# A change to a kernel

A Trainium2 kernel in raw Bass. Each change is traced through the code before it is run; then its result is given, and at the end why.

## The inputs

From the reference program:

~~~python
D_MODEL = 1024
BATCH = 1
SEQ = 256
DEPTH = 1
N_MEM = 256
MEM_HEADS = 4
MEM_HEAD_DIM = 128
MEM_WIDTH = MEM_HEADS * MEM_HEAD_DIM
GDN_HEADS = 4
GDN_HEAD_DIM = 128
GDN_WIDTH = GDN_HEADS * GDN_HEAD_DIM
GDN_CONV = 4
GDN_CHUNK = 64
CONV_WIDTH = 512
SHORT_CONV = 3
N_BRANCH = 3
N_EXPERTS = 32
TOP_K = 4
D_FF_EXPERT = 1024
SWIGLU_LIMIT = 7.0
SWIGLU_ALPHA = 1.702
MOE_BLOCK = 256
LN_EPS = 1e-5
RMS_EPS = 1e-6
DEEPNORM_ALPHA = (2 * DEPTH) ** 0.25
DEEPNORM_BETA = (8 * DEPTH) ** -0.25
IN_SPLIT_SIZES = (3 * GDN_WIDTH, GDN_HEADS, GDN_HEADS, GDN_WIDTH,
                  CONV_WIDTH, CONV_WIDTH, CONV_WIDTH, MEM_WIDTH, N_BRANCH * D_MODEL)
D_IN_PROJ = 3 * GDN_WIDTH + 2 * GDN_HEADS + GDN_WIDTH + 3 * CONV_WIDTH + MEM_WIDTH + N_BRANCH * D_MODEL
kernel_name = 'hybrid_gdn_shortconv_memxattn_moe_deepnorm'
_drawn_inputs = setup_inputs
def setup_inputs(seed: int = 0) -> dict:
    key = jax.random.key(seed)
    ks = jax.random.split(key, 24)
    f32 = jnp.float32
    L = DEPTH
    def nrm(k, shape, scale):
        return jax.random.normal(k, shape, f32) * scale
    dt = jnp.exp(jax.random.uniform(ks[7], (L, GDN_HEADS), f32, float(np.log(1e-3)), float(np.log(1e-1))))
    return {
        'x': nrm(ks[0], (BATCH, SEQ, D_MODEL), 1.0),
        'mem': nrm(ks[1], (BATCH, N_MEM, D_MODEL), 1.0),
        'ln0_g': 1.0 + nrm(ks[2], (D_MODEL,), 0.02),
        'ln0_b': nrm(ks[3], (D_MODEL,), 0.02),
        'w_in': nrm(ks[4], (L, D_MODEL, D_IN_PROJ), D_MODEL ** -0.5),
        'conv_qkv': nrm(ks[5], (L, GDN_CONV, 3 * GDN_WIDTH), GDN_CONV ** -0.5),
        'conv_mix': nrm(ks[6], (L, SHORT_CONV, CONV_WIDTH), SHORT_CONV ** -0.5),
        'a_log': jnp.log(jax.random.uniform(ks[8], (L, GDN_HEADS), f32, 1.0, 16.0)),
        'dt_bias': dt + jnp.log(-jnp.expm1(-dt)),
        'gdn_norm': 1.0 + nrm(ks[9], (L, GDN_HEAD_DIM), 0.02),
        'w_mem_kv': nrm(ks[10], (L, D_MODEL, 2 * MEM_WIDTH), D_MODEL ** -0.5),
        'w_br': nrm(ks[11], (L, N_BRANCH, GDN_WIDTH, D_MODEL), GDN_WIDTH ** -0.5),
        'w_o': nrm(ks[12], (L, D_MODEL, D_MODEL), DEEPNORM_BETA * D_MODEL ** -0.5),
        'ln1_g': 1.0 + nrm(ks[13], (L, D_MODEL), 0.02),
        'ln1_b': nrm(ks[14], (L, D_MODEL), 0.02),
        'w_router': nrm(ks[15], (L, D_MODEL, N_EXPERTS), D_MODEL ** -0.5),
        'b_router': nrm(ks[16], (L, N_EXPERTS), 0.01),
        'w_gate_up': nrm(ks[17], (L, N_EXPERTS, D_MODEL, 2 * D_FF_EXPERT), D_MODEL ** -0.5),
        'b_gate_up': nrm(ks[18], (L, N_EXPERTS, 2 * D_FF_EXPERT), 0.01),
        'w_down': nrm(ks[19], (L, N_EXPERTS, D_FF_EXPERT, D_MODEL), DEEPNORM_BETA * D_FF_EXPERT ** -0.5),
        'b_down': nrm(ks[20], (L, N_EXPERTS, D_MODEL), 0.01),
        'ln2_g': 1.0 + nrm(ks[21], (L, D_MODEL), 0.02),
        'ln2_b': nrm(ks[22], (L, D_MODEL), 0.02),
    }
def setup_inputs(seed=0):
    import zlib
    import numpy as np
    out = dict(_drawn_inputs(seed))
    spreads = {}
    factors = {'gdn_norm': 4.293,
     'b_router': 2.933,
     'b_gate_up': 8.0,
     'b_down': 8.0,
     'ln2_g': 2.751,
     'ln2_b': 2.828}
    for name, (base, spread) in spreads.items():
        noise = np.random.default_rng([zlib.crc32(name.encode()), seed]).standard_normal(out[name].shape)
        drawn = base * np.exp(spread * noise) if base else spread * noise
        out[name] = __import__('jax').numpy.asarray(drawn.astype(out[name].dtype))
    for name, factor in factors.items():
        out[name] = (out[name] * factor).astype(out[name].dtype)
    return out
~~~

## The kernel

This version passes the check below. Parts that the changes do not touch are left out, as marked.

~~~python
from contextlib import ExitStack
import concourse.bass as bass
from concourse import mybir
F32 = mybir.dt.float32
F32R = mybir.dt.float32r
I32 = mybir.dt.int32
U32 = mybir.dt.uint32
BF16 = mybir.dt.bfloat16
ALU = mybir.AluOpType
ACT = mybir.ActivationFunctionType
AX = mybir.AxisListType
P = 128
D = 1024
T = 256
NT = T // P
KD = D // P
H = 4
DH = 128
W = H * DH
NMEM = 256
CHUNK = 64
NPB = NT * H
# ... lines 23 to 29 left out
SLOT = 4096
RAW = 3
PIECE = SLOT // 4
SPLITS = 3
# ... lines 34 to 40 left out
RMS_EPS = 1e-6
ALPHA = 2 ** 0.25
LIMIT = 7.0
SWIGLU_ALPHA = 1.702
NOT_HERE = 1000.0
BIG = 1e30
C_QKV, C_AB = 0, 3 * W
C_Z = C_AB + 2 * H
C_XC, C_GB, C_GC, C_QM = C_Z + W, C_Z + 2 * W, C_Z + 3 * W, C_Z + 4 * W
C_GL = C_Z + 5 * W
# ... lines 51 to 63 stand in the diff
    + ["olen", "onorm"]
)
def mixer_schedule():
    order = [("memT", 0), ("prep", 0), ("memT", 1), ("prep", 1), ("memT", 2), ("memT", 3)]
    order += [("ln stats", t) for t in range(NT)] + [("prep", 2), ("prep", 3)] + [("ln root", t) for t in range(NT)]
# ... lines 69 to 87 stand in the diff
        order += [attention.pop(0)]
        order += [("g", s) for s in g[:2 if len(g) > KD - n else 1]]
        g = g[2 if len(g) > KD - n else 1:]
    assert not g and not attention
    for b in (2, 1, 0):
        order += [("gate", b, n) for n in range(KD)] if b < 2 else []
        for n in range(KD):
            order += [("br", b, n)]
            if b == 0:
                order += [("sum hi", n)] + ([("sum", n - 1)] if n else [])
            if b == 2:
                order += {0: [("g", "olen")], 3: [("g", "onorm")]}.get(n, [])
        order += [("sum", KD - 1)] if b == 0 else []
        order += [("ya", 0)] if b == 2 else []
    order += [("wo", 0, t) for t in range(NT)]
    order += [("wo", 1, 0), ("ln", 1, 0), ("wo", 1, 1), ("ln", 1, 1), ("x1T", 0, 0), ("x1T", 0, 1)]
    order += [("x1T", 1, 0), ("x1T", 1, 1), ("logits", 0), ("logits", 1)]
    order += [("rank", 0)]
# ... lines 106 to 108 left out
    for s in order:
# ... lines 110 to 127 left out
def hybrid_layer(nc, x, mem, ln0_g, ln0_b, w_in, conv_qkv, conv_mix, a_log, dt_bias, gdn_norm,
                 w_mem_kv, w_br, w_o, ln1_g, ln1_b, w_router, b_router, w_gate_up, b_gate_up,
                 w_down, b_down, ln2_g, ln2_b, out):
    with ExitStack() as ctx:
        def sb(name, shape, dt=F32, scope=ctx):
            return scope.enter_context(nc.sbuf_tensor(name, shape, dt))
        def sem(name):
            return ctx.enter_context(nc.semaphore(name))
# ... lines 136 to 138 left out
        ROW_B, N_ROWS = ROW_G + KD, ROW_G + 2 * KD
        ps = [ctx.enter_context(nc.psum_tensor(f"bank{n}", [P, 512], F32)) for n in range(8)]
        class Space:
            def __init__(self, tensor, size):
                self.tensor, self.size, self.used = tensor, size, 0
            def at(self, start, *shape):
# ... lines 145 to 152 left out
            def new(self, *shape):
                a, n = self.at(self.used, *shape), 1
                for k in shape:
                    n *= k
                self.used += n
                return a
        hx = sb("hx", [P, NT, D])
        raw01 = sb("raw", [P, 2, SLOT])
        ident = sb("ident", [P, P])
        ones = sb("ones", [P, P])
        before = sb("before", [P, P])
# ... lines 164 to 167 left out
        tiny = Space(sb("tiny", [P, 172]), 172)
        ln_stats = [[tiny.new(6) for _ in range(2)] for _ in range(NT)]
        ln_mv, ln_std, ln_rstd = tiny.new(NT, 2), tiny.new(NT), tiny.new(NT)
        eps_ln, eps_rms = tiny.new(1), tiny.new(1)
        pre_g, beta = tiny.new(NT, H), tiny.new(NT, H)
        gb_o = tiny.used
        t_a, t_b, t_c = tiny.new(NT, H), tiny.new(NT, H), tiny.new(NT, H)
        gb_cols = tiny.at(gb_o, 2, KD)
# ... lines 176 to 186 stand in the diff
        raw = [raw01[:, 0, :], raw01[:, 1, :], e.new(SLOT)]
        R = 1024
        o_pad = e.used; e.new(3 * R)
        squares = e.at(o_pad, 2 * H, T)
        T1, LTs = e.at(o_pad, NPB, CHUNK), [e.at(o_pad + R, NPB, CHUNK), e.at(o_pad + 2 * R, NPB, CHUNK)]
        nq, o_tok = e.at(o_pad, H, 2 * T), e.at(o_pad + 2 * R, NT, W)
        o_qkv = e.used; qkvT = e.new(12, T)
        qT, kT, vT = qkvT[:, 0:H, :], qkvT[:, H:2 * H, :], qkvT[:, 2 * H:3 * H, :]
        u_tok = e.at(o_qkv + R, NT, W)
        kbe, vbeta = e.at(o_qkv + R, NPB, P), e.at(o_qkv + 2 * R, NPB, P)
        o_eb = e.used; expg = e.new(NPB, P)
        state, vnew = e.at(o_eb, H, DH), e.at(o_eb + W, H, DH)
        LT = e.new(NPB, P)
        blocks = e.at(e.used, LEVELS + 1, P)
        kend = e.new(NPB, P)
        zs, qm, kmT = e.new(H, T), e.new(H, T), e.new(H, NMEM)
        assert e.used >= 4 * SLOT
        vm = e.new(NT, W)
        decayT_o = e.used; decayT = e.new(NPB, P)
        yaT = e.at(decayT_o, H, T)
        o_gb = e.used; gb, xc = e.new(H, T), e.new(H, T)
        first_gates = e.at(o_gb, KD, T)
# ... lines 209 to 224 left out
        block_upper, block_ones, negmask = (sb(n, [P, P], scope=early) for n in ("block_upper", "block_ones", "negmask"))
# ... lines 226 to 280 left out
        h_turned, h_split = sem("h_turned"), sem("h_split")
# ... lines 282 to 290 left out
        bank_free = [sem(f"bank_free{n}") for n in range(BANKS)]
        bank_hi = sem("bank_hi")
        x1_added = sem("x1_added")
        consts, pads = sem("consts"), sem("pads")
        cols_turned, cols_ready = sem("cols_turned"), sem("cols_ready")
        pool_chain, dve_chain, act_chain = sem("pool_chain"), sem("dve_chain"), sem("act_chain")
        ln_var, ln_root, ln_done = sem("ln_var"), sem("ln_root"), sem("ln_done")
# ... lines 298 to 304 stand in the diff
        ya_ready, ya_hi, ya_split = sem("ya_ready"), sem("ya_hi"), sem("ya_split")
        sum_ready, sum_hi = sem("sum_ready"), sem("sum_hi")
        r_max, r_exp, r_mask, r_sel, r_cols, r_items, r_turned = (sem(n) for n in (
            "r_max", "r_exp", "r_mask", "r_sel", "r_cols", "r_items", "r_turned"))
        moe_consts = sem("moe_consts")
        onehots, gathered, tokens_in = sem("onehots"), sem("gathered"), sem("tokens_in")
        rows_copied, x_turned, tokens_cut = sem("rows_copied"), sem("x_turned"), sem("tokens_cut")
# ... lines 312 to 342 left out
        def piece_views(q):
            n, j = q // 4, q % 4
            kind = MIXER_SLOTS[n][0]
            flat, hi, lo = raw[n % RAW], w_hi[:, q % SPLITS, :], w_lo[:, q % SPLITS, :]
            if kind == "br":
                k, src = H, flat.rearrange("p (k n) -> p k n", k=H)[:, :, 2 * P * j:2 * P * (j + 1)]
            elif kind in ("kv", "wo"):
                k, src = 2, flat.rearrange("p (k n) -> p k n", k=KD)[:, 2 * j:2 * j + 2, :]
            else:
                k, src = KD, flat.rearrange("p (k n) -> p k n", k=KD)[:, :, P * j:P * (j + 1)]
            return src, hi.rearrange("p (k n) -> p k n", k=k), lo.rearrange("p (k n) -> p k n", k=k)
        def as_f32(a):
            return a.bitcast(F32)
        GP, GD, GA = {}, {}, {}
        gp = gd = ga = 0
# ... lines 358 to 366 stand in the diff
        CHUNK_ROWS = [slice(CHUNK * n, CHUNK * (n + 1)) for n in range(P // CHUNK)]
        def act_gdn(act, name):
            a = nc.scalar
            if name == "decay":
                act.wait_ge(g_dve, GD["decay"])
                for n in range(2):
                    a.activation(expg[:, H * n:H * n + H, :].rearrange("p a b -> p (a b)"), ps[4 + n][:, :], ACT.Exp)
                a.activation(bexp, gcum, ACT.Exp).then_inc(g_act, 1)
                a.activation(kend_s, kend_s, ACT.Exp).then_inc(g_act, 1)
# ... lines 376 to 386 stand in the diff
                for p in range(NPB):
                    ins = a.activation(kend[:, p, :], ps[4 + p // 4][:, (p % 4) * P:(p % 4 + 1) * P], ACT.Copy,
                                       scale=kend_s[:, p // H, p % H:p % H + 1])
                ins.then_inc(g_act, 1)
            elif name.startswith("lx") and name != "lx0":
                act.wait_ge(g_pe, GP[name])
                a.copy(T1.rearrange("p a b -> p (a b)"), ps[4][:, :]).then_inc(g_act, 1)
            elif name == "kcum":
                act.wait_ge(g_pe, GP[name])
                for s, rows in enumerate(CHUNK_ROWS):
                    a.mul(nq_tiles[:, :, :, 3 * CHUNK * s:3 * CHUNK * s + CHUNK],
                          ps[4 + s][:, :].rearrange("p (t h n) -> p t h n", t=NT, h=H), -1.0)
                a.copy(nq_tiles[:, :, :, CHUNK:3 * CHUNK], qT.rearrange("p h (t n) -> p t h n", t=NT)).then_inc(g_act, 1)
            elif name.startswith("state"):
                c = int(name[5:])
                rows = CHUNK_ROWS[1 - c % 2]
                act.wait_ge(g_pe, GP[name])
# ... lines 404 to 410 stand in the diff
            mm, tr = nc.tensor.matmul, nc.tensor.transpose
            def out4(n):
                return ps[4 + n // 4][:, (n % 4) * P:(n % 4 + 1) * P]
            def spread(a, t, n):
                return a[:, t, n:n + 1].broadcast_to([P, P])
            def out_c(b, rows, p):
# ... lines 417 to 449 stand in the diff
                for p in range(NPB):
                    for rows in CHUNK_ROWS:
                        ins = mm(out_c(6, rows, p), chunk_T(kT, p)[:, rows], chunk_T(qT, p)[:, rows], start=True, stop=True)
            elif name == "tokens":
                pe.wait_ge(g_dve, GD["scores"])
                for p in range(NPB):
                    tr(out4(p), chunk_T(kT, p), ident[:])
                for p in range(NPB):
                    ins = tr(out4(NPB + p), chunk_T(vT, p), ident[:])
            elif name.startswith("lx"):
                n = int(name[2:])
                pe.wait_ge(g_pool, n + 1)
                pe.wait_ge(g_dve, GD["tokens"] if n == 0 else GD["lx0"] if n == 1 else GD[f"xlx{n - 1}"])
                pe.wait_ge(g_act, GA["tokens"])
                for p in range(NPB):
                    for rows in CHUNK_ROWS:
                        ins = mm(out_c(4, rows, p), LTs[n % 2][rows, p, :], ident[rows, rows] if n == 0 else X[rows, p, :],
                                 start=True, stop=True)
            elif name.startswith("xlx"):
                n = int(name[3:])
                pe.wait_ge(g_act, GA[f"lx{n}"])
                for p in range(NPB):
                    for rows in CHUNK_ROWS:
                        ins = mm(out_c(4, rows, p), T1[rows, p, :], XT[rows, p, :], start=True, stop=True)
                if n < LEVELS - 1:
                    for p in range(NPB):
                        for rows in CHUNK_ROWS:
                            ins = mm(out_c(6, rows, p), XT[rows, p, :], T1[rows, p, :], start=True, stop=True)
            elif name == "kcum":
                pe.wait_ge(g_dve, GD[f"xlx{LEVELS - 1}"])
                for p in range(NPB):
                    for s, rows in enumerate(CHUNK_ROWS):
                        mm(out_c(4 + s, slice(0, P), p), kbe[rows, p, :], XT[rows, p, :], start=True, stop=True)
                for p in range(NPB):
# ... lines 484 to 486 left out
            elif name == "vnew0":
                return
            elif name.startswith("vnew"):
                c = int(name[4:])
                pe.wait_ge(g_act, GA[f"state{c - 1}"])
                pe.wait_ge(g_dve, GD[f"state{c - 1}"])
                for h in range(H):
                    ins = mm(ps[6][:, h * DH:(h + 1) * DH], nq[:, h, c * P:(c + 1) * P], state[:, h, :],
                             start=(h == 0), stop=False, skip_group_check=True)
            elif name.startswith("state"):
# ... lines 497 to 502 stand in the diff
                             start=(c == 0 and h == 0), stop=True, skip_group_check=True)
                if c < T // CHUNK - 1:
                    for h in range(H):
                        ins = mm(ps[5][:, h * DH:(h + 1) * DH], kend[rows, t * H + h, :], new[rows, h, :], start=True, stop=True)
            elif name == "olen":
                return
            elif name == "olen":
                return
            elif name == "onorm":
                pe.wait_ge(g_dve, GD["olen"])
                for t in range(NT):
                    for h in range(H):
                        n = h * NT + t
                        ins = tr(out4(n), o_tok[:, t, h * DH:(h + 1) * DH], ident[:])
            ins.then_inc(g_pe, 1)
        def dve_gdn(v, name, step):
            d = nc.vector
# ... lines 520 to 556 stand in the diff
                for rows in CHUNK_ROWS:
                    step(d.tensor_tensor(LTc[rows], LTc[rows], decayT[rows, :, rows], ALU.mult))
                for rows in CHUNK_ROWS:
                    d.tensor_tensor(decayTc[rows], decayT[rows, :, rows], ps[6][rows, :].rearrange("p (a n) -> p a n", a=NPB), ALU.mult)
                qv = qT.rearrange("p h (t n) -> p t h n", t=NT)
                ev = expg.rearrange("p (t h) n -> p t h n", t=NT)
                for t in range(NT):
                    ins = d.tensor_tensor(qv[:, t, :, :], qv[:, t, :, :], ev[:, t, :, :], ALU.mult)
                ins.then_inc(g_dve, 1)
            elif name == "tokens":
                v.wait_ge(g_pe, GP[name])
# ... lines 568 to 570 left out
                for t in range(NT):
                    scaled(vbeta, 6 + t, t, beta)
                v.wait_ge(g_act, GA[name])
                for t in range(NT):
                    ins = scaled(kbe, 4 + t, t, bexp)
                ins.then_inc(g_dve, 1)
            elif name == "lx0":
                v.wait_ge(g_pool, 1)
                d.tensor_tensor(XT, ident_8, LTs[0], ALU.subtract)
                v.wait_ge(g_pe, GP[name])
                d.tensor_tensor(X, ident_8, ps[4][:, :].rearrange("p (a n) -> p a n", a=NPB), ALU.subtract).then_inc(g_dve, 1)
            elif name.startswith("xlx"):
                v.wait_ge(g_pe, GP[name])
# ... lines 584 to 587 left out
                ins.then_inc(g_dve, 1)
            elif name == "kcum":
                v.wait_ge(g_pe, GP[name])
                for t in range(NT):
                    ins = d.tensor_copy(u_tok[:, t, :], ps[6 + t][:, :])
                ins.then_inc(g_dve, 1)
            elif name in ("vnew0", "state3"):
                return
            elif name.startswith("vnew"):
                c = int(name[4:])
                rows = CHUNK_ROWS[c % 2]
                v.wait_ge(g_pe, GP[name])
                d.tensor_tensor(flat(vnew)[rows, :], u_tok[rows, c // 2, :], ps[6][rows, :], ALU.add).then_inc(g_dve, 1)
            elif name.startswith("state"):
                c = int(name[5:])
                v.wait_ge(g_pe, GP[name])
                for h in range(H):
                    o = ps[5][:, h * DH:(h + 1) * DH]
                    if c == 0:
                        ins = d.tensor_copy(state[:, h, :], o)
                    else:
                        ins = d.scalar_tensor_tensor(out=state[:, h, :], in0=state[:, h, :],
                                                     scalar=chunk_decay[:, (c // 2) * H + h, c % 2:c % 2 + 1],
                                                     in1=o, op0=ALU.mult, op1=ALU.add)
                ins.then_inc(g_dve, 1)
                v.wait_ge(g_dve, GD[name])
            elif name == "olen":
# ... lines 615 to 621 stand in the diff
                                ALU.mult).then_inc(g_dve, 1)
            elif name == "onorm":
                v.wait_ge(g_pe, GP[name])
                for n in range(2):
                    for s in range(2):
                        def half(a, s):
                            return a.rearrange("p (m s n) -> p m s n", s=2, n=CHUNK)[:, :, s, :]
                        cols = slice(512 * n, 512 * n + 512)
                        ins = d.scalar_tensor_tensor(out=half(flat(yaT)[:, cols], s), in0=half(ps[4 + n][:, :], 1 - s),
                                                     scalar=small_cols[:, ROW_NORM:ROW_NORM + 1], in1=half(flat(zs)[:, cols], s),
                                                     op0=ALU.mult, op1=ALU.mult)
                ins.then_inc(ya_ready, 1)
        def wait_copied(eng, kind, count):
            units = [u for u in UNITS if u[0] == kind][:count]
            for b in range(BANKS):
                turns = [turn_of(u) for u in units if bank_of(u) == b]
                if turns:
                    eng.wait_ge(bank_free[b], max(turns))
        def wait_sums(eng, count):
            for c in range(max(0, count - BANKS), count):
                eng.wait_ge(bank_free[bank_of(("br", 0, c))], turn_of(("br", 0, c)))
        def prep_lo(eng, ops, q, who):
            if lo_engine(q) == who:
                src, hi, lo = piece_views(q)
                eng.wait_ge(split_hi, q + 1)
                ops.tensor_tensor(lo, src, as_f32(hi), ALU.subtract).then_inc(split_lo[who], 1)
        def slot_dma(sp, n, j=0):
            kind, c = MIXER_SLOTS[n]
            dst = raw[n % RAW]
            if kind == "br":
                dst, src = dst.rearrange("p (k n) -> p k n", k=H), w_br[0, c].rearrange("(k p) n -> p k n", p=P)
            else:
                m = {"kv": w_mem_kv, "in": w_in, "wo": w_o}[kind][0]
                dst = dst.rearrange("p (k n) -> p k n", k=KD)
                src = m.rearrange("(k p) n -> p k n", p=P)[:, :, c:c + W]
            if n >= RAW:
                raw_spent(sp, n - RAW)
            if kind == "kv":
                sp.dma_start(dst[:, 2 * j:2 * j + 2, :], src[:, 2 * j:2 * j + 2, :]).then_inc(piece_in[4 * n + j], 16)
            else:
                sp.dma_start(dst, src).then_inc(raw_in[n % RAW], 16)
# ... lines 663 to 667 left out
        def chunk_dma(sp, c, gu, dn, dst, landed):
            if c < 4:
                src = gu[4 * P * (c // 2):4 * P * (c // 2 + 1), :].rearrange("(p k) n -> p (k n)", k=4)
                src = src[:, SLOT * (c % 2):SLOT * (c % 2 + 1)]
            else:
                src = dn[4 * P * (c - 4):4 * P * (c - 3), :].rearrange("(p k) n -> p (k n)", k=4)
            sp.dma_start(dst, src).then_inc(landed, 16)
# ... lines 675 to 683 left out
        def chunk_spent(eng, m, items=0):
            i, c = items + m // EC, m % EC
            if c == 3:
                eng.wait_ge(gu_done, i + 1)
            elif c == 5:
                eng.wait_ge(down_done, i + 1)
            else:
                eng.wait_ge(chunks_used, 4 * i + (c + 1 if c < 3 else 4))
# ... lines 692 to 695 left out
        def _(sp):
            def bcast(dst, src, done):
                sp.dma_start(dst, src).then_inc(done, 16)
# ... lines 699 to 784 left out
        def _(pool):
            chain = [0]
            def step(ins):
                chain[0] += 1
                ins.then_inc(pool_chain, 1)
                pool.wait_ge(pool_chain, chain[0])
            eng = nc.gpsimd
# ... lines 792 to 795 left out
            eng.memset(eps_rms, RMS_EPS).then_inc(consts, 1)
            eng.memset(upad[:, :, 0:2], 0.0).then_inc(pads, 1)
# ... lines 798 to 809 left out
            def decay_masks():
# ... lines 811 to 814 left out
                eng.tensor_scalar(negmask[:], block_upper[:], -1.0, BIG, ALU.add, ALU.mult).then_inc(consts, 1)
            def level_mask_of(n):
                step(eng.tensor_tensor(level_mask[:, n, :], blocks[:, n + 1, :], blocks[:, n, :], ALU.subtract))
                step(eng.affine_select(out=level_mask[:, n, :], in_=level_mask[:, n, :], pattern=[[1, P]],
                                       compare_op=ALU.is_gt, fill=0.0, base=0, channel_multiplier=-1))
            def chunk_masks():
                for rows in CHUNK_ROWS:
                    step(eng.tensor_copy(chunk_ident[rows, :], ident[rows, rows]))
                    step(eng.tensor_copy(chunk_mask[rows, :, :], level_mask[rows, :, rows]))
# ... lines 824 to 826 left out
            MASK_LEVEL = {("g", "tokens"): 0}
            MASK_LEVEL.update({("g", f"lx{n - 1}"): n for n in range(1, LEVELS)})
            for s in SCHEDULE:
                if s[0] == "prep":
                    prep_lo(pool, eng, s[1], "pool")
                    if s[1] == 1:
                        block_masks(range(4, LEVELS + 1))
                    if s[1] == 3:
                        decay_masks()
                    if s[1] in LEVEL_AFTER:
# ... lines 837 to 842 stand in the diff
                        pool.wait_ge(g_dve, GD["scores"])
                    if n >= 2:
                        pool.wait_ge(g_pe, GP[f"lx{n - 2}"])
                    if n == 2:
                        pool.wait_ge(g_dve, GD["lx0"])
                    m = chunk_mask[:, n:n + 1, :].broadcast_to([P, NPB, CHUNK])
                    eng.tensor_tensor(LTs[n % 2], LTc, m, ALU.mult).then_inc(g_pool, 1)
            wait_sums(pool, KD)
            eng.iota(slot_iota.rearrange("p (a b) -> p a b", b=CAP), pattern=[[0, 2], [1, CAP]], base=-int(NOT_HERE),
                     channel_multiplier=0, allow_small_or_imprecise_dtypes=True)
            step(eng.iota(part_iota, pattern=[[0, P]], base=0, channel_multiplier=1,
                          allow_small_or_imprecise_dtypes=True))
            for r in range(1, 4):
                step(eng.tensor_scalar(part_iota[NE * r:NE * (r + 1), :], part_iota[NE * r:NE * (r + 1), :], float(-NE * r),
                                       None, ALU.add))
            eng.iota(e_iota, pattern=[[1, NE]], base=0, channel_multiplier=0,
                     allow_small_or_imprecise_dtypes=True)
            eng.memset(ranks, NOT_HERE)
            eng.memset(weights, 0.0)
            eng.memset(ids, 0.0).then_inc(moe_consts, 1)
        @block.scalar
        def _(act):
            chain = [0]
            a = nc.scalar
            def step(ins):
                chain[0] += 1
                ins.then_inc(act_chain, 1)
                act.wait_ge(act_chain, chain[0])
            def ln_root_of(n, t):
                act.wait_ge(ln_var, NT * n + t + 1)
                a.activation(ln_std[:, t:t + 1], ln_mv[:, t, 1:2], ACT.Sqrt, bias=eps_ln[:, 0:1]).then_inc(ln_root, 1)
            def bank(u, n=T):
                return ps[bank_of(u)][:, 0:n]
            def silu(n):
                act.wait_ge(bank_free[bank_of(("qkv", n))], turn_of(("qkv", n)))
                a.activation(qkvT[:, n, :], qkvT[:, n, :], ACT.Silu).then_inc(silu_done, 1)
            act.wait_ge(consts, 2)
            a.activation(ln_std[:, 0:1], eps_ln, ACT.Sqrt)
            for s in SCHEDULE:
# ... lines 882 to 885 left out
                if kind == "prep":
# ... lines 887 to 895 left out
                    src, hi, _ = piece_views(q)
                    a.copy(hi, src).then_inc(split_hi, 1)
# ... lines 898 to 917 left out
                elif kind == "qkv":
# ... lines 919 to 921 left out
                    a.activation(qkvT[:, s[1], :], bank(s), ACT.Copy,
                                 scale=small_cols[:, 36 + s[1]:37 + s[1]]).then_inc(first_tap, 1)
# ... lines 924 to 927 left out
                elif kind == "decay functions":
                    act.wait_ge(bank_free[bank_of(("abT", 0))], turn_of(("abT", 0)))
# ... lines 930 to 936 left out
                    a.activation(t_b, t_b, ACT.Ln, bias=1.0).then_inc(ab_act, 1)
                elif kind == "z":
                    a.activation(zs[:, s[1], :], bank(s), ACT.Silu).then_inc(free, 1)
                elif kind == "xc":
                    a.copy(xc[:, s[1], :], bank(s)).then_inc(free, 1)
                elif kind == "gb":
                    a.copy(gb[:, s[1], :], bank(s)).then_inc(free, 1)
                elif kind == "qm":
                    a.copy(qm[:, s[1], :], bank(s)).then_inc(free, 1)
                    if s[1] == 0:
                        act.wait_ge(yb_ready, 1)
                        wait_copied(act, "vm", 2)
                        a.copy(src_hi[:, H:2 * H, :], xc).then_inc(yb_hi, 1)
                elif kind == "score":
                    act.wait_ge(att_max, s[1] + 1)
                    for t in range(NT):
                        ins = a.activation(probs[:, s[1], t, :], ps[bank_of(s)][:, t * T:(t + 1) * T], ACT.Exp,
                                           bias=s_neg[:, s[1], t:t + 1], scale=DH ** -0.5,
# ... lines 955 to 979 left out
                elif kind == "x1T":
                    t, j = s[1:]
                    if j == 0:
                        for k in range(4):
                            ins = a.activation(x1T[:, k, t * P:(t + 1) * P], ps[bank_of(s)][:, k * P:(k + 1) * P],
                                               ACT.Identity, scale=small_cols[:, ROW_G + k:ROW_G + k + 1],
                                               bias=small_cols[:, ROW_B + k:ROW_B + k + 1])
                        ins.then_inc(free, 1)
                elif kind == "logits" and s[1] == 1:
                    for t in range(NT):
                        act.wait_ge(r_max, t + 1)
                        a.activation(el[:, t, :], logits[:, t, :], ACT.Exp, bias=r_neg[:, t:t + 1])
                        a.activation(top_e[:, t, 0:TOPK], top_v[:, t, 0:TOPK], ACT.Exp,
                                     bias=r_neg[:, t:t + 1], accum_out=r_sum[:, t:t + 1]).then_inc(r_exp, 1)
# ... lines 994 to 998 left out
            def item(i):
                copy_rows(i + 1)
                act.wait_ge(gate_cut, i + 1)
                a.activation(sig1, gate1, ACT.Sigmoid, scale=SWIGLU_ALPHA).then_inc(sig_done, 1)
# ... lines 1003 to 1017 left out
        def _(pe):
            mm = nc.tensor.matmul
            tr = nc.tensor.transpose
            def piece(q):
                pe.wait_ge(split_lo[lo_engine(q)], lo_count(q))
                _, hi, lo = piece_views(q)
# ... lines 1024 to 1028 left out
            def project(s, rhs_hi, rhs_lo, c=0, nk=KD):
                hi, lo = piece(PIECES_OF[s][-1])
                for k in range(nk):
                    if s == ("qkv", 0) and k % 4 == 0:
                        pe.wait_ge(h_split, 3 + k // 4)
# ... lines 1034 to 1056 left out
            def project_rows(s, lhs_hi, lhs_lo, sums=False, apart=False):
                both = [s, s[:-1] + (1,)]
                order = [(j, t) for j in range(4) for t in range(NT)]
                if sums:
                    order = [(j, t) for t in range(NT) for j in (0, 1)] + order[4:]
                if apart:
                    order = order[:4] + [(j, t) for t in range(NT) for j in (2, 3)]
# ... lines 1064 to 1090 left out
            for s in SCHEDULE:
# ... lines 1092 to 1094 left out
                if kind == "cols":
                    pe.wait_ge(rows_in, 80)
                    tr(ps[3][:, 0:N_ROWS], small_rows[:, :], ident[0:N_ROWS, 0:N_ROWS]).then_inc(cols_turned, 1)
# ... lines 1098 to 1130 left out
                elif kind == "abT":
                    pe.wait_ge(bank_free[bank_of(("ab", 0))], turn_of(("ab", 0)))
# ... lines 1133 to 1137 left out
                elif kind == "score":
                    wait_copied(pe, "qm", s[1] + 1)
# ... lines 1140 to 1196 left out
            def bias():
# ... lines 1198 to 1331 left out
        def _(v):
            d = nc.vector
            chain = [0]
            def step(ins):
                chain[0] += 1
                ins.then_inc(dve_chain, 1)
                v.wait_ge(dve_chain, chain[0])
            def half_stats(t, c):
                return d.bn_stats(ln_stats[t][c], hx[:, t, 512 * c:512 * c + 512])
            def variance(t):
                d.bn_aggr(ln_mv[:, t, :], tiny.at(12 * t, 12)).then_inc(ln_var, 1)
# ... lines 1343 to 1369 left out
            for s in SCHEDULE:
# ... lines 1371 to 1403 left out
                if kind == "log decay":
# ... lines 1405 to 1407 left out
                    d.tensor_tensor(g_log, t_c, ea.rearrange("p (a h) -> p a h", a=1).broadcast_to([P, NT, H]),
                                    ALU.mult).then_inc(g_dve_scal, 1)
# ... lines 1410 to 1432 left out
                if kind == "hT":
# ... lines 1434 to 1437 left out
                    d.tensor_tensor(lo, ps[4 + 2 * t + j][:, :].rearrange("p (a b) -> p a b", b=P), as_f32(hi),
                                    ALU.subtract).then_inc(h_split, 1)
# ... lines 1440 to 1444 left out
                if kind in ("memT", "ym"):
                    hi_parts += 1
                    v.wait_ge(bank_hi, hi_parts)
                    if kind == "memT":
                        hi, lo = (p[:, 2 * s[1]:2 * s[1] + 2, :] for p in (src_hi, src_lo))
                        src = bk[:, :].rearrange("p (a b) -> p a b", a=2)
                    else:
                        hi, lo = (p[:, s[1], :] for p in (src_hi, src_lo))
                        src = bk[:, 0:T]
                    d.tensor_tensor(lo, src, as_f32(hi), ALU.subtract).then_inc(free, 1)
                elif kind == "qkv":
                    c = s[1]
                    o = qkvT[:, c, :]
                    v.wait_ge(first_tap, c + 1)
                    for back in range(1, 4):
                        tap = 12 * (3 - back) + c
                        ins = d.scalar_tensor_tensor(out=o[:, back:T], in0=bk[:, 0:T - back], scalar=small_cols[:, tap:tap + 1],
                                                     in1=o[:, back:T], op0=ALU.mult, op1=ALU.add)
# ... lines 1463 to 1471 stand in the diff
                elif kind == "abT":
                    full()
                    v.wait_ge(adt_in, 32)
                    ab = bk[:, 0:NT * 2 * H].rearrange("p (t n) -> p t n", t=NT)
                    for t in range(NT):
                        step(d.tensor_tensor(pre_g[:, t, :], ab[:, t, 0:H], adt[:, 1, :], ALU.add))
                    d.tensor_copy(beta, ab[:, :, H:2 * H]).then_inc(free, 1)
                elif kind == "gc":
                    full()
                    if s[1] == 0:
                        wait_copied(v, "xc", 4)
                        v.wait_ge(pads, 1)
                    d.tensor_tensor(upad[:, s[1], 2:2 + T], bk[:, 0:T], xc[:, s[1], :], ALU.mult).then_inc(free, 1)
                elif kind == "gb":
                    c = s[1]
                    if c == 0:
                        wait_copied(v, "gc", 4)
                    o = xc[:, c, :]
                    step(d.tensor_scalar(o, upad[:, c, 0:T], small_cols[:, ROW_MIX + c:ROW_MIX + c + 1], None, ALU.mult))
                    for j in range(1, 3):
                        step(d.scalar_tensor_tensor(out=o, in0=upad[:, c, j:j + T], scalar=small_cols[:, ROW_MIX + 4 * j + c:ROW_MIX + 4 * j + c + 1],
                                                    in1=o, op0=ALU.mult, op1=ALU.add))
# ... lines 1494 to 1497 left out
                elif kind == "qm" and s[1] == 1:
                    v.wait_ge(yb_hi, 1)
                    d.tensor_tensor(src_lo[:, H:2 * H, :], xc, as_f32(src_hi[:, H:2 * H, :]), ALU.subtract).then_inc(yb_split, 1)
                elif kind == "score":
# ... lines 1502 to 1504 left out
                    d.tensor_scalar(s_neg[:, h, :], s_max[:, h, :], -DH ** -0.5, None, ALU.mult).then_inc(att_max, 1)
                elif kind == "br":
# ... lines 1507 to 1512 left out
                    else:
# ... lines 1514 to 1516 left out
                        if b == 1:
                            d.tensor_tensor(m, bk[:, 0:T], m, ALU.add).then_inc(free, 1)
                        else:
                            d.tensor_tensor(bk[:, 0:T], bk[:, 0:T], m, ALU.add).then_inc(sum_ready, 1)
                elif kind == "wo":
# ... lines 1522 to 1524 left out
                    d.scalar_tensor_tensor(out=o, in0=o, scalar=ALPHA, in1=bk[:, :], op0=ALU.mult, op1=ALU.add).then_inc(free, 1)
# ... lines 1526 to 1537 left out
                elif kind == "logits":
# ... lines 1539 to 1543 left out
                    d.tensor_tensor(logits[:, t, :], bk[:, 0:NE], br_bc[:], ALU.add).then_inc(free, 1)
# ... lines 1545 to 1575 left out
            def copy_tokens(i):
# ... lines 1577 to 1581 left out
                d.tensor_tensor(slots, slots, over_slots(1), ALU.add).then_inc(tokens_in, 1)
            def hidden(i):
# ... lines 1584 to 1591 left out
                d.scalar_tensor_tensor(out=h_tok, in0=ps[2][:, :], scalar=1.0, in1=gate1, op0=ALU.add, op1=ALU.mult).then_inc(hid_done, 1)
# ... lines 1593 to 1622 left out
            def further_items():
# ... lines 1624 to 1634 left out
                d.tensor_scalar(count_i[0:1, :], ps[3][0:1, 1:2], float(NE), None, ALU.add).then_inc(r_sel, 1)
# ... lines 1636 to 1650 left out
            for t in range(NT):
# ... lines 1652 to 1655 left out
                d.bn_aggr(ln_mv[:, t, :], tiny.at(12 * t, 12)).then_inc(ln_var, 1)
            for t in range(NT):
# ... lines 1658 to 1660 left out
                for c in range(2):
# ... lines 1662 to 1664 left out
                    d.scalar_tensor_tensor(out=o, in0=o, scalar=ln_rstd[:, t:t + 1],
                                           in1=lnp2[:, 1, 512 * c:512 * c + 512], op0=ALU.mult, op1=ALU.add).then_inc(half_out, 1)
# ... lines 1667 to 1688 left out
~~~

## The check

Each version is built for the chip and then run in the instruction-level simulator with its race detector on. The run must end, and the outputs must be finite and agree with the reference within bounds. A version can fail by a data race, a semaphore race, a deadlock, NaN or inf, wrong values, a read of memory that it has not written, or a refusal by the build. The simulator fills memory that was never written with NaN and refuses most reads of bytes that still belong to an earlier tile.

## Change 1, to the kernel above

~~~diff
--- before.py
+++ after.py
@@ -51,13 +51,13 @@
 MIXER_SLOTS = (
     [("kv", 0), ("kv", W)]
     + [("in", C_QKV + W * n) for n in range(3)]
-    + [("in", c) for c in (C_Z, C_XC, C_GC, C_GB, C_QM)]
+    + [("in", c) for c in (C_XC, C_GC, C_GB, C_QM, C_Z)]
     + [s for b in (2, 1, 0) for s in (("in", C_GL + D * b), ("in", C_GL + D * b + W), ("br", b))]
     + [("wo", 0), ("wo", W)]
 )
 N_MIX = len(MIXER_SLOTS)
 GDN_STEPS = (
-    ["scalars", "decay", "norms", "lengths", "scores", "tokens"]
+    ["norms", "scalars", "decay", "scores", "tokens"]
     + ["lx0"] + [f"{half}{n}" for n in range(1, LEVELS) for half in ("lx", "xlx")]
     + ["kcum"]
     + [f"{half}{n}" for n in range(T // CHUNK) for half in ("vnew", "state")]
@@ -69,19 +69,19 @@
     order += [("km", 0), ("ln", 0, 0), ("prep", 4), ("prep", 5), ("ln", 0, 1), ("prep", 6), ("km copy",), ("prep", 7), ("prep", 8)]
     order += [("hT", t, j) for t in range(NT) for j in range(2)] + [("prep", 9), ("vm", 0), ("prep", 10), ("vm", 1), ("cols",)]
     order += [("ab split",)]
-    order += [("qkv", 0), ("qkv", 1), ("ab", 0), ("qkv", 2), ("abT", 0), ("qkv", 3), ("decay functions",)]
-    order += [("qkv", 4), ("qkv", 5), ("log decay",), ("qkv", 6), ("qkv", 7)] + [("g", "scalars"), ("qkv", 8), ("qkv", 9), ("g", "decay")]
-    order += [("qkv", 10), ("qkv", 11)]
-    g = [s for s in GDN_STEPS if s not in ("scalars", "decay", "olen", "onorm")]
-    long = [(kind, n) for kind in ("z", "xc", "gc", "gb", "qm") for n in range(4)]
-    order += [long.pop(0) for _ in range(2)]
+    order += [("qkv", 0), ("qkv", 1), ("ab", 0), ("qkv", 2), ("abT", 0)] + [("qkv", n) for n in range(3, 12)]
+    order += [("decay functions",), ("g", "norms")]
+    g = [s for s in GDN_STEPS if s not in ("norms", "scalars", "decay", "olen", "onorm")]
+    long = [(kind, n) for kind in ("xc", "gc", "gb", "qm", "z") for n in range(4)]
+    at = {("xc", 1): [("log decay",)], ("xc", 2): [("g", "scalars")], ("xc", 3): [("g", "decay")]}
     for unit in long:
-        order += [unit]
-        if unit not in (("xc", 0), ("xc", 2)):
+        order += [unit] + at.get(unit, [])
+        if unit[0] != "xc" and unit != ("gc", 0):
             order += [("g", g.pop(0))]
         if unit[0] == "qm":
             order += [("score", unit[1])] + ([("soft", unit[1] - 1)] if unit[1] else [])
-    order += [("soft", H - 1)]
+        if unit == ("z", 0):
+            order += [("soft", H - 1)]
     attention = [("pT", 0), ("pT", 1), ("ym", 0), ("pT", 2), ("ym", 1), ("pT", 3), ("ym", 2), ("ym", 3)]
     for n in range(KD):
         order += [("gate", 2, n)]
@@ -176,11 +176,12 @@
         ids_o = tiny.used
         g_log, ea = tiny.new(NT, H), tiny.new(H)
         gcum, bexp, kend_s = tiny.new(NT, H), tiny.new(NT, H), tiny.new(NT, H)
+        beta_k = t_a
         chunk_decay = tiny.new(NPB, 2)
         ids, cnt, ext, ext2 = tiny.at(ids_o, ITEMS), *(tiny.at(ids_o + ITEMS + n, 1) for n in range(3))
         assert ids_o + ITEMS + 3 <= tiny.used
         o_ss, o_rs = tiny.new(NPB), tiny.new(NPB)
-        inv_norm = tiny.new(NT, 2 * H)
+        o_eps, log_k = tiny.new(NT, H), tiny.new(NT, H)
         early = ExitStack()
         EARLY = 21900 + SLOT
         e = Space(sb("early", [P, EARLY], scope=early), EARLY)
@@ -298,7 +299,7 @@
         silu_done = sem("silu_done")
         g_pe, g_dve, g_act, g_pool = sem("g_pe"), sem("g_dve"), sem("g_act"), sem("g_pool")
         ab_split, ab_act = sem("ab_split"), sem("ab_act")
-        g_dve_scal, g_dve_sq = sem("g_dve_scal"), sem("g_dve_sq")
+        g_dve_scal, squared = sem("g_dve_scal"), sem("squared")
         att_max, att_p = sem("att_max"), sem("att_p")
         gated = sem("gated")
         yb_ready, yb_hi, yb_split = sem("yb_ready"), sem("yb_hi"), sem("yb_split")
@@ -358,9 +359,9 @@
         for name in GDN_STEPS:
             gp += name not in ("vnew0", "olen")
             GP[name] = gp
-            ga += {"lx0": 0, "decay": 3, "norms": 1, "tokens": 1, "kcum": 1, "olen": 1}.get(name, 1 if name.startswith(("lx", "state")) else 0)
+            ga += {"lx0": 0, "decay": 3, "norms": 2, "tokens": 1, "kcum": 1, "olen": 1}.get(name, 1 if name.startswith(("lx", "state")) else 0)
             GA[name] = ga
-            gd += {"lx0": 1, "scalars": 1, "decay": 1, "norms": 1, "lengths": 1, "scores": 1, "tokens": 1, "olen": 2, "kcum": 1, "vnew0": 0, "state3": 0}.get(
+            gd += {"lx0": 1, "scalars": 1, "decay": 1, "norms": 1, "scores": 1, "tokens": 1, "olen": 2, "kcum": 1, "vnew0": 0, "state3": 0}.get(
                 name, 1 if name.startswith(("xlx", "vnew", "state")) else 0)
             GD[name] = gd
         nq_tiles = nq.rearrange("p h (t n) -> p t h n", t=NT)
@@ -376,11 +377,10 @@
                 a.activation(decayT, decayT, ACT.Exp).then_inc(g_act, 1)
             elif name == "norms":
                 act.wait_ge(g_pe, GP["norms"])
-                for t in range(NT):
-                    for n in range(2):
-                        ins = a.activation(inv_norm[:, t, 4 * n:4 * n + 4], ps[4 + 2 * t + n][:, 0::P], ACT.Sqrt,
-                                           bias=eps_rms[:, 0:1])
-                ins.then_inc(g_act, 1)
+                a.activation(log_k, ps[5][:, 0:NPB].rearrange("p (t h) -> p t h", t=NT), ACT.Ln,
+                             bias=eps_rms[:, 0:1]).then_inc(g_act, 1)
+                act.wait_ge(g_act, GA["norms"] - 1)
+                a.activation(beta_k, log_k, ACT.Exp, scale=-0.5).then_inc(g_act, 1)
             elif name == "tokens":
                 act.wait_ge(g_pe, GP["tokens"])
                 act.wait_ge(g_act, GA["decay"])
@@ -404,7 +404,7 @@
                 a.copy(o_tok[rows, c // 2, :], ps[6][rows, :]).then_inc(g_act, 1)
             elif name == "olen":
                 act.wait_ge(g_dve, GD["state3"] + 1)
-                a.activation(o_rs, o_ss, ACT.Sqrt, bias=eps_rms[:, 0:1], scale=1.0 / DH).then_inc(g_act, 1)
+                a.activation(o_rs, o_ss, ACT.Sqrt).then_inc(g_act, 1)
         def pt4(h):
             return pT[:, 2 * (h % 2):2 * (h % 2) + 2, :]
         def pe_gdn(pe, name):
@@ -417,33 +417,27 @@
                 return ps[b][rows, p * CHUNK:(p + 1) * CHUNK]
             def chunk_T(a, p):
                 return a[:, p % H, (p // H) * P:(p // H + 1) * P]
-            if name == "scalars":
+            if name == "norms":
+                pe.wait_ge(squared, 2 * H)
+                pe.wait_ge(h_split, 2 * NT)
+                for n in range(2 * H):
+                    for t in range(NT):
+                        at = t * H + n % H
+                        ins = mm(ps[4 + n // H][:, at:at + 1], squares[:, n, t * P:(t + 1) * P], ones[:, 0:1], start=True, stop=True)
+            elif name == "scalars":
                 pe.wait_ge(g_dve_scal, 1)
                 pe.wait_ge(consts, 3)
                 mm(ps[3][:, 0:NPB], block_upper[:], g_log, start=True, stop=True)
                 ins = mm(ps[3][:, NPB:2 * NPB], block_ones[:], g_log, start=True, stop=True)
             elif name == "decay":
                 pe.wait_ge(g_dve, GD["scalars"])
-                pe.wait_ge(h_split, 2 * NT)
                 for p in range(NPB):
                     mm(out4(p), spread(g_log, p // H, p % H), block_upper[:], start=True, stop=True)
                 for p in range(NPB):
-                    ins = mm(out4(NPB + p), spread(beta, p // H, p % H), ident[:], start=True, stop=True)
-            elif name == "norms":
-                pe.wait_ge(g_dve_sq, 1)
+                    ins = mm(out4(NPB + p), spread(beta_k, p // H, p % H), ident[:], start=True, stop=True)
+            elif name == "scores":
                 pe.wait_ge(g_dve, GD["decay"])
-                pe.wait_ge(g_act, GA["decay"])
-                for t in range(NT):
-                    for n in range(2 * H):
-                        ins = mm(out4(t * 2 * H + n), squares[:, n, t * P:(t + 1) * P], ones[:], start=True, stop=True)
-            elif name == "lengths":
-                pe.wait_ge(g_dve, GD["norms"])
-                for n in range(2 * H):
-                    for t in range(NT):
-                        ins = mm(ps[4 + n // 2][:, (n % 2) * T + t * P:(n % 2) * T + (t + 1) * P],
-                                 spread(inv_norm, t, n), ident[:], start=True, stop=True)
-            elif name == "scores":
-                pe.wait_ge(g_dve, GD["lengths"])
+                pe.wait_ge(g_act, GA["decay"] - 2)
                 for p in range(NPB):
                     for rows in CHUNK_ROWS:
                         mm(out_c(4, rows, p), chunk_T(kT, p)[:, rows], chunk_T(kT, p)[:, rows], start=True, stop=True)
@@ -497,6 +491,8 @@
                 c = int(name[5:])
                 t, rows, others = c // 2, CHUNK_ROWS[c % 2], CHUNK_ROWS[1 - c % 2]
                 pe.wait_ge(g_dve, GD[f"vnew{c}"])
+                if c == 0:
+                    pe.wait_ge(g_act, GA["kcum"])
                 new = vnew if c else u_tok[:, 0, :].rearrange("p (h n) -> p h n", h=H)
                 for h in range(H):
                     ins = mm(ps[6][others, h * DH:(h + 1) * DH], decayTc[rows, t * H + h, :], new[rows, h, :],
@@ -520,37 +516,31 @@
             def flat(a):
                 return a.rearrange("p a b -> p (a b)")
             ident_8 = chunk_ident[:].rearrange("p (a n) -> p a n", a=1).broadcast_to([P, NPB, CHUNK])
-            if name == "scalars":
+            if name == "norms":
+                v.wait_ge(g_pe, GP[name])
+                d.tensor_scalar(o_eps, ps[4][:, 0:NPB].rearrange("p (t h) -> p t h", t=NT), RMS_EPS, RMS_EPS * DH,
+                                ALU.add, ALU.mult).then_inc(g_dve, 1)
+            elif name == "scalars":
+                v.wait_ge(g_act, GA["norms"])
+                step(d.tensor_tensor(beta_k, beta_k, beta, ALU.mult))
                 v.wait_ge(g_pe, GP[name])
                 step(d.tensor_copy(gcum, ps[3][:, 0:NPB].rearrange("p (t h) -> p t h", t=NT)))
-                d.tensor_tensor(kend_s, ps[3][:, NPB:2 * NPB].rearrange("p (t h) -> p t h", t=NT), gcum,
+                step(d.scalar_tensor_tensor(out=log_k, in0=log_k, scalar=0.5, in1=gcum, op0=ALU.mult, op1=ALU.add))
+                d.tensor_tensor(kend_s, ps[3][:, NPB:2 * NPB].rearrange("p (t h) -> p t h", t=NT), log_k,
                                 ALU.subtract).then_inc(g_dve, 1)
             elif name == "decay":
                 v.wait_ge(g_pe, GP[name])
                 for p in range(NPB):
                     d.scalar_tensor_tensor(out=decayT[:, p, :], in0=ps[4 + p // 4][:, (p % 4) * P:(p % 4 + 1) * P],
-                                           scalar=gcum[:, p // H, p % H:p % H + 1], in1=negmask[:],
+                                           scalar=log_k[:, p // H, p % H:p % H + 1], in1=negmask[:],
                                            op0=ALU.subtract, op1=ALU.add)
                 for n in range(2):
                     ins = d.tensor_copy(flat(LT[:, H * n:H * n + H, :]), ps[6 + n][:, :])
                 ins.then_inc(g_dve, 1)
-            elif name == "norms":
+            elif name == "scores":
                 v.wait_ge(g_act, GA["decay"])
-                step(d.tensor_tensor(bexp, bexp, beta, ALU.mult))
+                step(d.tensor_tensor(bexp, bexp, beta_k, ALU.mult))
                 step(d.tensor_copy(chunk_decay, expg[:, :, CHUNK - 1::CHUNK]))
-                v.wait_ge(g_act, GA[name])
-                d.reciprocal(inv_norm, inv_norm).then_inc(g_dve, 1)
-            elif name == "lengths":
-                v.wait_ge(g_pe, GP[name])
-                for n in range(2):
-                    o = flat(kT)[:, 512 * n:512 * n + 512]
-                    d.tensor_tensor(o, o, ps[6 + n][:, :], ALU.mult)
-                for n in range(2):
-                    o = flat(qT)[:, 512 * n:512 * n + 512]
-                    ins = d.scalar_tensor_tensor(out=o, in0=o, scalar=DH ** -0.5, in1=ps[4 + n][:, :],
-                                                 op0=ALU.mult, op1=ALU.mult)
-                ins.then_inc(g_dve, 1)
-            elif name == "scores":
                 v.wait_ge(g_pe, GP[name])
                 for rows in CHUNK_ROWS:
                     step(d.tensor_tensor(LTc[rows], LT[rows, :, rows], ps[4][rows, :].rearrange("p (a n) -> p a n", a=NPB), ALU.mult))
@@ -615,7 +605,9 @@
                 v.wait_ge(g_act, GA["state3"])
                 of = o_tok.rearrange("p t (h n) -> p (t h) n", h=H)
                 step(d.tensor_tensor(LT, of, of, ALU.mult))
-                d.tensor_reduce(o_ss, LT, AX.X, ALU.add).then_inc(g_dve, 1)
+                step(d.tensor_reduce(o_ss, LT, AX.X, ALU.add))
+                d.scalar_tensor_tensor(out=o_ss, in0=o_ss, scalar=1.0 / DH, in1=o_eps.rearrange("p t h -> p (t h)"),
+                                       op0=ALU.mult, op1=ALU.add).then_inc(g_dve, 1)
                 v.wait_ge(g_act, GA[name])
                 step(d.reciprocal(o_rs, o_rs))
                 d.tensor_tensor(of, of, o_rs.rearrange("p (a b) -> p a b", b=1).broadcast_to([P, NPB, P]),
@@ -837,6 +829,18 @@
                         level_mask_of(LEVEL_AFTER[s[1]])
                     if s[1] == 22:
                         chunk_masks()
+                if s[0] == "qkv" and 1 <= s[1] <= 2 * H:
+                    c = s[1] - 1
+                    pool.wait_ge(silu_done, c + 1)
+                    if c < H:
+                        def halves(a):
+                            return a.rearrange("p (t s n) -> p t s n", t=NT, s=2)
+                        for k in range(2):
+                            src = halves(qkvT[:, c, :])[:, :, 1 - k, :]
+                            ins = eng.tensor_tensor(halves(squares[:, c, :])[:, :, k, :], src, src, ALU.mult)
+                    else:
+                        ins = eng.tensor_tensor(squares[:, c, :], qkvT[:, c, :], qkvT[:, c, :], ALU.mult)
+                    ins.then_inc(squared, 1)
                 if s in MASK_LEVEL:
                     n = MASK_LEVEL[s]
                     if n == 0:
@@ -1463,9 +1467,6 @@
                         if back < 3:
                             step(ins)
                     ins.then_inc(free, 1)
-                    if c == 11:
-                        v.wait_ge(silu_done, 12)
-                        d.tensor_tensor(squares, qkvT[:, 0:2 * H, :], qkvT[:, 0:2 * H, :], ALU.mult).then_inc(g_dve_sq, 1)
                 elif kind == "ab":
                     full()
                     d.tensor_copy(ab_rows[0:2 * H, :], bk[0:2 * H, 0:T]).then_inc(free, 1)
~~~

### Trace

1. Hunks in order.
- MIXER_SLOTS: the C_Z slot moves behind C_QM.
- GDN_STEPS: "norms" first, "lengths" dropped.
- Schedule: "decay functions" and norms follow qkv 11; log decay, scalars and decay follow xc 1, 2, 3; z units last; ("soft", 3) after ("z", 0).
- tiny: `beta_k = t_a`; `o_eps`, `log_k` (8 + 8) replace `inv_norm` (16).
- `squared` replaces `g_dve_sq`; ga gives norms 2, gd loses lengths.
- ACT norms: Ln of ps[5][:, 0:8] into log_k, Exp into beta_k. ACT olen: plain Sqrt.
- PE: norms writes single columns of ps[4], ps[5]; decay loses the h_split wait; scores waits `GA["decay"] - 2`; state0 waits kcum.
- DVE: new norms (o_eps), scalars, decay, scores; olen adds o_eps.
- Pool: squares of qkv 0..7. DVE loses the c == 11 squares and its `silu_done` 12 wait.

2. Counts. GP: norms 1, scalars 2, decay 3, scores 4, tokens 5. GA: norms 2, scalars 2, decay 5, scores 5, tokens 6. GD: norms 1, scalars 2, decay 3, scores 4, tokens 5. ACT norms increments twice and decay three times, as tabled. `GA["decay"] - 2` = 3 is the `bexp` Exp, issued after both expg reads of ps[4], ps[5].

3. Schedule. g holds scores, tokens, lx0, 2(LEVELS−1) lx/xlx steps, kcum and 8 vnew/state steps. block_masks ranges up to LEVELS, and a 64-row chunk suggests LEVELS = 6, giving 22. The long loop pops for 20 − 4 − 1 = 15 units, leaving 7 for the 8 gate turns; an empty slice is harmless and `assert not g` holds. The old figures were 24 − 16 = 8. Slot order xc, gc, gb, qm, z matches the unit order. How ACT places silu (lines 924 to 927) is left out. At ("qkv", s) Pool waits `silu_done` ≥ s, a silu of an earlier chunk, so no cycle shows in the printed lines.

4. PE norms. n = 0, t = 0 writes ps[4][:, 0]; n = 3, t = 1 gives at = 7 in ps[4]; n = 4, t = 0 gives ps[5][:, 0]; n = 7, t = 1 gives ps[5][:, 7]. Each is its own start/stop group, so clearing bits costs no data. `squared` ≥ 8 covers Pool c = 0..7 (s = 1..8). For c < 4, Pool issues two instructions and only the second increments. Both act on the same partitions per core, and GPSIMD is FIFO per core; whether the detector credits the first write is open, the Trainium skill does not say. `h_split` ≥ 4 frees banks 4 to 7 from hT, as the old decay wait did. DVE reads bank 4 and ACT reads bank 5, different banks.

5. Does `beta_k` overwrite t_a while it is in use? ACT writes it in norms, directly after "decay functions". DVE "log decay" now runs after xc 1, later in the schedule. Its printed line reads t_c and ea; lines 1405 to 1407, which form t_c, and ACT lines 930 to 936 are left out. The printed last ACT line is `Ln(t_b, bias=1.0)`, the tail of a softplus. Whether t_a is read in log decay is not visible, so this suspicion stays open and cannot carry the verdict. `gb_cols` also aliases t_a and t_b, as before the change.

6. Bank reuse by PE decay, which writes ps[4..7]. It waits g_dve ≥ 2. That increment comes after DVE's o_eps read of ps[4] in queue order, and after `v.wait_ge(g_act, GA["norms"])`, which follows ACT's Ln read of ps[5]. Both reads are closed.

7. PE scores writes ps[4] and ps[6]. g_dve ≥ 3 covers DVE's reads of ps[4..7]; g_act ≥ 3 covers the expg reads. PE tokens waits g_dve ≥ 4, behind `v.wait_ge(g_act, GA["decay"])`. Closed.

8. Same-engine hazards on DVE. `log_k` is rewritten in scalars under `step`, so the kend_s read and the decay pointer-scalar read follow a semaphore wait. `beta_k` is stepped before PE reads it (g_dve ≥ 2). ACT's part of `beta` comes from "decay functions", which precedes ACT norms on the queue, and the wait g_act ≥ 2 follows; DVE completes `beta` under `step` in "log decay", before scalars. ACT Ln to Exp is closed by `act.wait_ge(g_act, GA["norms"] - 1)`. `eps_rms` is memset on Pool and the g_pe chain through `squared` follows it. In olen the reduce is stepped before the o_eps add; o_eps was written long before, with many steps in between.

9. Removed wait `silu_done` ≥ 12. PE tokens transposes vT (chunks 8..11). It waits g_dve ≥ 4, which follows g_act ≥ 5, incremented by ACT instructions issued after silu 11 if silu 11 is placed by "decay functions" or xc 3. That placement is left out. DVE's in-place scaling of qT in scores follows Pool's reads through squared → g_pe 1 → DVE norms. T1/LTs overwrite `squares` only after GD["scores"], long after PE norms.

10. Values. Let r = 1/|k| = exp(−0.5·log_k), beta_k = β·r, log_k' = gcum + ln|k|.
- decayT[j, i] = exp(g_i − g_j)·r_j.
- LTc[j, i] = β_i r_i · (k_j·k_i) · r_j · decay, the normalised product.
- decayTc[j, i] = decay · r_j · (k_j·q_i), with q raw.
- kbe = k·exp(g)·β·r, kend = k·exp(g_end − g)·r; vbeta keeps `beta`.
All match normalised k. With q raw, o' = o·|q|·√DH, so mean(o²) + eps = (mean(o'²) + eps·DH·|q|²)/(DH·|q|²). `o_eps` = (|q|² + eps)·eps·DH, as required.

11. Row layout of o_eps. state c copies `o_tok[rows, c // 2]` with rows = CHUNK_ROWS[1 − c % 2], so o_tok holds the chunk halves swapped, undone in onorm by `half(ps, 1 - s)`. Pool writes squares half k from source half 1 − k for q only, so o_eps partitions are swapped the same way, while log_k stays in natural order. Column order t·H + h matches `(t h)` of o_ss. Consistent.

12. The new wait in state0: ACT kcum reads ps[4], ps[5], and state0 writes ps[5]; `pe.wait_ge(g_act, GA["kcum"])` orders that. Tiny space is unchanged at 16 columns. Pool operands are all in SBUF. The fp32 matmul with one moving column has a PSUM output and SBUF inputs, and Ln reads PSUM from ACT; both are permitted placements. The z units now run after ("soft", 3) begins and before onorm reads zs; onorm comes in the ("br", 2, 3) turn, behind many g_act waits issued after the z Silu.

13. Weighing. No printed line shows a certain fault. The algebra, the swapped halves and the bank waits all close. The open points rest on omitted lines: first the t_a alias against log decay (step 5), then silu 11 before the vT transposes, then the uncounted first Pool write. The riskiest visible new access is PE decay overwriting ps[5] after ACT's Ln read, closed by `v.wait_ge(g_act, GA["norms"])` ahead of the g_dve increment that PE awaits. The forecast is a pass, with a data race the likeliest alternative.

Verdict before the run: it passes the check (chance of passing: 62 in 100).

### Result

The version passed the check. It also gave the right result on a Trainium2 chip.

## Why change 1 passed

A near version failed with a data race:

~~~text
PsumBankConflict: PSUM bank conflict (core 0): Activation READ(bank4) and the earlier DVE READ(bank4) both use PSUM bank 4, partitions 0-31, and nothing orders them: the earlier instruction is DVE instruction #75 and engine Activation is only synchronized with DVE instructions through #74.
Prior Instruction I-5802 : DVE TensorScalarPtr wait:S[g_pe]>=1 out=[dt.float32@tiny_set+142:[[172, 128], [1, 8]]] in=[dt.float32@bank4_set:[[512, 128], [1, 8]], 0.000001, 0.000128] op0=AluOpType.add reverse0=False op1=AluOpType.mult reverse1=False apply_transpose=False is_tensor_scalar_addr=False is_scalar_tensor_tensor=False is_tensor_tensor_scan=False negate_second_output=False  update:S[g_dve]++1
[cut]
~~~

From that version to this one:

~~~diff
--- before.py
+++ after.py
@@ -378,5 +378,5 @@
             elif name == "norms":
                 act.wait_ge(g_pe, GP["norms"])
-                a.activation(log_k, ps[4][:, NPB:2 * NPB].rearrange("p (t h) -> p t h", t=NT), ACT.Ln,
+                a.activation(log_k, ps[5][:, 0:NPB].rearrange("p (t h) -> p t h", t=NT), ACT.Ln,
                              bias=eps_rms[:, 0:1]).then_inc(g_act, 1)
                 act.wait_ge(g_act, GA["norms"] - 1)
@@ -423,6 +423,6 @@
                 for n in range(2 * H):
                     for t in range(NT):
-                        at = NPB * (n // H) + t * H + n % H
-                        ins = mm(ps[4][:, at:at + 1], squares[:, n, t * P:(t + 1) * P], ones[:, 0:1], start=True, stop=True)
+                        at = t * H + n % H
+                        ins = mm(ps[4 + n // H][:, at:at + 1], squares[:, n, t * P:(t + 1) * P], ones[:, 0:1], start=True, stop=True)
             elif name == "scalars":
                 pe.wait_ge(g_dve_scal, 1)
@@ -492,4 +492,6 @@
                 t, rows, others = c // 2, CHUNK_ROWS[c % 2], CHUNK_ROWS[1 - c % 2]
                 pe.wait_ge(g_dve, GD[f"vnew{c}"])
+                if c == 0:
+                    pe.wait_ge(g_act, GA["kcum"])
                 new = vnew if c else u_tok[:, 0, :].rearrange("p (h n) -> p h n", h=H)
                 for h in range(H):
~~~

The tightest place is the "norms" step, where two engines read PSUM behind the same wait. DVE does `v.wait_ge(g_pe, GP[name])` and ACT does `act.wait_ge(g_pe, GP["norms"])`, both for g_pe ≥ 1, and no semaphore orders their two reads against each other.

The deciding rule is in the Trainium skill, page "PSUM — Partial Sum Buffer": two different engines that access one bank and 32-partition quadrant at the same time collide, read against read included, even at disjoint columns.

The near version wrote all sixteen sums into `ps[4][:, at:at + 1]` with `at = NPB * (n // H) + t * H + n % H`. DVE read columns 0 to 7 and ACT read `ps[4][:, NPB:2 * NPB]`, columns 8 to 15. The message shows I-5802, the DVE TensorScalarPtr with constants 0.000001 and 0.000128 (`RMS_EPS`, `RMS_EPS * DH`), which is the `o_eps` instruction. The message is cut before naming the Activation READ(bank4); it fits the Ln into `log_k`, the one ACT instruction whose bank the repair changes. Message and skill page agree.

This version writes `ps[4 + n // H][:, at:at + 1]`: q sums (n = 0 to 3) go to bank 4, k sums (n = 4 to 7) to bank 5. ACT reads `ps[5][:, 0:NPB]`, so each bank has one reader in this step and no wait between the two reads is needed. The third differing hunk, the `GA["kcum"]` wait in state0, orders ACT's kcum reads before the write of `ps[5]` and has no part in this message.

The trace in hindsight. Step 4 decided it: "DVE reads bank 4 and ACT reads bank 5, different banks." One step is false in part: step 12 has the z units run after ("soft", 3) begins, but the schedule appends `("soft", H - 1)` after `("z", 0)`, as step 1 says, so z 0 comes before it. Step 13 also lists the first Pool write among the points that rest on omitted lines, though its lines are printed. The verdict hangs on neither.

It gave that point one line without the rule, and step 13 ranked another access riskiest. Step 3 guessed LEVELS = 6; steps 5 and 9 rested on left-out lines. Step 4 left the first Pool write open citing "does not say"; the Trainium skill, page "GPSIMD Engine Reference", says each core serves its own partitions and moves on after finishing its share, which supports the order on the chip; of the detector it says nothing, as the step holds. The pass settles the `t_a` alias, silu placement and that write for the checker; the chip result was also right.

To carry over. When a change makes ACT and DVE read matmul results behind the same PE wait, list the PSUM bank each one reads. Disjoint columns of one bank and quadrant still collide, so the readers need separate banks or quadrants, or a semaphore between them.
